# A change to a kernel

A Trainium2 kernel in raw Bass. Each change is traced through the code before it is run; then its result is given, and at the end why.

## The inputs

From the reference program:

~~~python
D_MODEL = 1024
BATCH = 1
SEQ = 256
DEPTH = 2
RMS_EPS = 1e-6
CONV_WIDTH = 4
N_BRANCH = 3
LRU_WIDTH = 1024
LRU_BLOCKS = 16
LRU_BLOCK_DIM = LRU_WIDTH // LRU_BLOCKS
LRU_C = 8.0
GDN_HEADS = 8
GDN_DK = 128
GDN_DV = 128
GDN_QK_WIDTH = GDN_HEADS * GDN_DK
GDN_V_WIDTH = GDN_HEADS * GDN_DV
GDN_CHUNK = 64
RWKV_HEADS = 16
RWKV_HD = 64
RWKV_WIDTH = RWKV_HEADS * RWKV_HD
RWKV_DECAY_RANK = 64
RWKV_ICLR_RANK = 64
RWKV_GATE_RANK = 128
RWKV_GN_EPS = 64e-5
RWKV_SIZES = (RWKV_WIDTH, RWKV_WIDTH, RWKV_WIDTH, RWKV_DECAY_RANK, RWKV_ICLR_RANK, RWKV_GATE_RANK)
RWKV_IN_WIDTH = sum(RWKV_SIZES)
RWKV_OFFSETS = tuple(sum(RWKV_SIZES[:i + 1]) for i in range(len(RWKV_SIZES) - 1))
IN_SIZES = (LRU_WIDTH, LRU_WIDTH, 2 * GDN_QK_WIDTH + GDN_V_WIDTH, GDN_V_WIDTH, GDN_HEADS, GDN_HEADS, RWKV_IN_WIDTH, N_BRANCH * D_MODEL)
IN_WIDTH = sum(IN_SIZES)
IN_OFFSETS = tuple(sum(IN_SIZES[:i + 1]) for i in range(len(IN_SIZES) - 1))
PEER_HEADS = 8
PEER_NKEYS = 128
~~~

The reference program's inputs, by name, type and shape:

~~~text
x: float32 [1, 256, 1024]
norm_mix_w: float32 [2, 1024]
norm_ffn_w: float32 [2, 1024]
final_norm_w: float32 [1024]
w_in: float32 [2, 1024, 12560]
lru_conv_w: float32 [2, 4, 1024]
lru_conv_b: float32 [2, 1024]
lru_w_a: float32 [2, 16, 64, 64]
lru_b_a: float32 [2, 1024]
lru_w_x: float32 [2, 16, 64, 64]
lru_b_x: float32 [2, 1024]
lru_lambda: float32 [2, 1024]
gdn_conv_w: float32 [2, 4, 3072]
gdn_a_log: float32 [2, 8]
gdn_dt_bias: float32 [2, 8]
gdn_norm_w: float32 [2, 128]
rwkv_mu: float32 [2, 3328]
rwkv_w0: float32 [2, 1024]
rwkv_w_up: float32 [2, 64, 1024]
rwkv_a0: float32 [2, 1024]
rwkv_a_up: float32 [2, 64, 1024]
rwkv_g_up: float32 [2, 128, 1024]
rwkv_k_k: float32 [2, 1024]
rwkv_k_a: float32 [2, 1024]
rwkv_r_k: float32 [2, 16, 64]
rwkv_lnx_w: float32 [2, 1024]
rwkv_lnx_b: float32 [2, 1024]
merge_b: float32 [2, 3072]
p_lru: float32 [2, 1024, 1024]
p_gdn: float32 [2, 1024, 1024]
p_rwkv: float32 [2, 1024, 1024]
w_out: float32 [2, 1024, 1024]
peer_wq: float32 [2, 1024, 2048]
peer_keys: float32 [2, 8, 2, 128, 128]
peer_u: float32 [2, 16384, 1024]
peer_v: float32 [2, 16384, 1024]
~~~

## The kernel

This version passes the check below. Parts that the changes do not touch are left out, as marked.

~~~python
import math
from contextlib import ExitStack
import concourse.bass as bass
from concourse import mybir
F32 = mybir.dt.float32
U32 = mybir.dt.uint32
F32R = mybir.dt.float32r
ALU = mybir.AluOpType
ACT = mybir.ActivationFunctionType
AX = mybir.AxisListType
P = 128
T = 256
D = 1024
KT = D // P
NB = T // P
# ... lines 16 to 20 left out
CH = 64
# ... lines 22 to 33 left out
class Steps:
    def __init__(self, sem, book, name, looped):
        self.sem, self.book, self.name, self.looped, self.n = sem, book, name, looped, 0
    def per(self):
        return self.book.get((self.name, "per"), 1)
    def prime(self, engine):
        engine.sem_inc(self.sem, self.per())
    def begin(self):
        self.n = 0
    def one(self, label=None):
        self.n += 1
        if label:
            self.book[self.name, label] = self.n
        return 1
    def end(self):
        self.book[self.name, "per"] = self.n
    def index(self, label):
        assert self.book.get("first") or (self.name, label) in self.book, (self.name, label)
        return self.book.get((self.name, label), 1)
    def at(self, label, i=0):
        return (i + 1) * self.per() + self.index(label) if self.looped else self.index(label)
    def before(self, label, i):
        return i * self.per() + self.index(label)
    def now(self, i=0):
        assert self.n > 0
# ... lines 59 to 63 left out
def _program(nc, ctx, A, out, book):
    def sb(name, shape, dt=F32):
        return ctx.enter_context(nc.sbuf_tensor(name, shape, dt))
# ... lines 67 to 69 left out
    def lsem(name):
        s = sem(name)
        cleared.append(s)
        return s
    def steps(name, looped=False):
        return Steps(lsem(name), book, name, looped)
# ... lines 76 to 78 left out
        at = sum(n for other, n in CONST_COLS[:[x for x, _ in CONST_COLS].index(name)])
# ... lines 80 to 85 left out
    after = const("after")
    gmask = const("gmask", rows=True)
    restart = const("restart")
# ... lines 89 to 95 stand in the diff
            self.at_ = at
        def __call__(self, *shape, dt=F32):
            n = math.prod(shape)
            assert self.at_ + n <= ARENA, (self.at_, n)
            v = arena[:, self.at_:self.at_ + n]
            self.at_ += n
            if dt is not F32:
                v = v.bitcast(dt)
            if len(shape) == 1:
                return v
            names = "abcd"[:len(shape)]
            return v.rearrange(f"p ({' '.join(names)}) -> p {' '.join(names)}", **{k: s for k, s in zip(names[1:], shape[1:])})
    base = Region(0)
    xn = base(KT, T)
    PEER = base.at_
    ya, yb, yc = base(KT, T), base(KT, T), base(KT, T)
    BRANCH = base.at_
# ... lines 113 to 120 left out
    def rmsnorm(tag, w, dst, ahead=None):
        V, E, S, G = steps(tag + "_vec"), steps(tag + "_pe"), steps(tag + "_act"), steps(tag + "_pool")
# ... lines 123 to 126 left out
        scaled = lambda engine, ks: engine.tensor_tensor(dst[:, ks], hw[:, ks], rs.unsqueeze(1).to_broadcast([P, ks.stop - ks.start, T]), ALU.mult)
        with nc.Block() as block:
# ... lines 129 to 133 left out
            def _(v):
# ... lines 135 to 141 left out
                scaled(v, slice(0, VEC)).then_inc(V.sem, V.one())
                v.wait_ge(V.sem, V.now())
            @block.tensor
            def _(te):
                for n, k in enumerate((0, 2, 4, 6)):
# ... lines 147 to 151 left out
            def _(a):
                for k in range(KT // 2, KT, 2):
                    a.activation(sq[:, k:k + 2], h[:, k:k + 2], ACT.Square).then_inc(S.sem, S.one(f"sq{k}"))
                for k in range(KT):
                    a.activation(hw[:, k], h[:, k], ACT.Copy, scale=w[:, k:k + 1]).then_inc(S.sem, S.one("hw"))
# ... lines 157 to 160 left out
            def _(g):
                g.wait_ge(V.sem, V.at("rs"))
                scaled(g, slice(VEC, KT)).then_inc(G.sem, G.one())
                g.wait_ge(G.sem, G.now())
    def project(te, ps, slot, x=None, ks=range(KT)):
        x = xn if x is None else x
# ... lines 167 to 172 stand in the diff
        a.activation(e, e, ACT.Exp, scale=-1.0).then_inc(S.sem, S.one(tag + "_e"))
    def softplus_log(v, V, x, e, z, z2, p, m):
# ... lines 175 to 191 left out
    class Lru:
        def __init__(self, at):
            self.V, self.S, self.E = steps("lru_vec"), steps("lru_act"), steps("lru_pe")
            self.pload = lsem("lru_params")
            r = Region(at)
            self.par = r(KT, len(LRU_COLS))
            self.wax = r(KT, 2, P)
            self.rr, self.ii, self.aa, self.bb = (r(KT, T) for _ in range(4))
            self.small = [r(KT) for _ in range(6)]
            self.c = {n: k for k, n in enumerate(LRU_COLS)}
# ... lines 202 to 278 left out
    halves = (slice(0, CH), slice(CH, P))
    passed = lsem("rwB_passed")
    def invert64_pe(te, E, S, V, G, i, NLM, T_, TT, X, bX, bY, bYT, fill, whole=False):
# ... lines 282 to 287 left out
        for lev in range(1, N_LEVELS):
# ... lines 289 to 291 left out
            te.sem_inc(passed, 1)
# ... lines 293 to 297 left out
            te.sem_inc(passed, 1)
# ... lines 299 to 302 left out
    def invert64_act(a, E, S, i, X, bX, fill):
        for lev in range(1, N_LEVELS):
            a.wait_ge(E.sem, E.at(f"inv{lev}X", i))
            a.activation(X, bX[:, 0:4 * CH].rearrange("p (m c) -> p m c", m=4), ACT.Copy).then_inc(S.sem, S.one(f"inv{lev}X"))
            fill(lev)
    def invert64_vec(v, E, V, i, T_, TT, bY, bYT, fill, whole=None):
        view = lambda b: b[:, 0:4 * CH].rearrange("p (m c) -> p m c", m=4)
        for lev in range(1, N_LEVELS):
# ... lines 311 to 315 left out
            if last and whole is not None:
                for rows in halves:
# ... lines 318 to 321 left out
    gdn_loaded = [lsem(f"gd_tile{s}") for s in range(4)]
    gdn_loaded_g = [lsem(f"gdG_tile{s}") for s in range(4)]
    merge_loaded = [lsem(f"mg_tile{s}") for s in range(4)]
    merge_loaded_out = [lsem(f"wo_tile{s}") for s in range(4)]
    def gdn_tile_a(sp, l, i, s):
        sp.dma_start(ring[:, s % 4, :], A["w_gdn"][l, i, s]).then_inc(gdn_loaded[s % 4], 16)
    def gdn_tile_g(sp, l, i, n):
        sp.dma_start(ring[:, 4 + n, :], A["w_gdn_side"][l, i, n]).then_inc(gdn_loaded_g[n], 16)
    def merge_tile(sp, l, k):
        sp.dma_start(ring[:, k % 4, :], A["p_gdn"][l, k]).then_inc(merge_loaded[k % 4], 16)
    def merge_tile_out(sp, l, k):
        sp.dma_start(ring[:, 4 + k % 4, :], A["w_out"][l, k]).then_inc(merge_loaded_out[k % 4], 16)
    rwkv_loaded = [lsem(f"rw_tile{s}") for s in range(4)]
    rwkv_loaded_f = [lsem(f"rwF_tile{s}") for s in range(5)]
    rwkv_loaded_lora = lsem("rw_lora_tiles")
    F_SLOT = 3
    def rwkv_tile(sp, l, i, s):
        sp.dma_start(ring[:, s, :], A["w_rwkv"][l, i, s]).then_inc(rwkv_loaded[s], 16)
    def rwkv_side_tile(sp, l, i, n):
        sp.dma_start(ring[:, F_SLOT + n, :], A["w_side"][l, i, n]).then_inc(rwkv_loaded_f[n], 16)
    def rwkv_first_tiles(sp, l):
        for s in range(2):
            sp.dma_start(ring[:, 6 + s, :], A["w_rwkv_lora"][l, s]).then_inc(rwkv_loaded_lora, 16)
        for s in range(3):
            rwkv_tile(sp, l, 0, s)
        for n in range(3):
# ... lines 348 to 356 stand in the diff
        r_ = Region(BRANCH)
# ... lines 358 to 364 left out
        Z = r_(3, T)
# ... lines 366 to 373 left out
        AVO = r_(4, P)
# ... lines 375 to 380 stand in the diff
        b2, b3, b4, b5, b6, b7 = banks[2:8]
        ps_in = [banks[s % 2][:, 0:T] for s in range(3)]
        f_bank = [banks[n][:, 0:T] for n in (0, 1, 1, 0, 1)]
# ... lines 384 to 387 left out
        with nc.Block() as block:
            @block.sync
            def _(sp):
# ... lines 391 to 393 left out
                sp.dma_start(small, A["rwkv_up"][l, 0]).then_inc(loaded[3], 16)
# ... lines 395 to 397 left out
                for n in range(3, 5):
# ... lines 399 to 435 stand in the diff
                            te.wait_ge(SF.sem, SF.at("f2", i))
                        elif more:
# ... lines 438 to 448 stand in the diff
                    a.activation(yb[:, i], f_bank[n], ACT.Identity, bias=lru_par[:, i, lc["cb"]:lc["cb"] + 1],
                                 scale=lru_par[:, i, lc["w3"]:lc["w3"] + 1]).then_inc(SF.sem, SF.one("f1"))
                else:
                    a.activation(zg[:, n - 2, i], f_bank[n], ACT.Identity, bias=merge_b[:, n - 2, bass.ds(i, 1)])\
                        .then_inc(SF.sem, SF.one(f"f{n}"))
            def vec_taps(v, i):
                v.wait_ge(SF.sem, SF.at("f1", i))
                for sh in (1, 2, 3):
                    if sh > 1:
                        v.wait_ge(VF.sem, VF.now(i))
                    v.scalar_tensor_tensor(yb[:, i, sh:T], f_bank[1][:, 0:T - sh], lru_par[:, i, 3 - sh:4 - sh],
                                           yb[:, i, sh:T], ALU.mult, ALU.add).then_inc(VF.sem, VF.one(f"tap{sh}"))
            def act_piece(a, i, s):
# ... lines 462 to 468 stand in the diff
                v.scalar_tensor_tensor(Z[:, s, 1:T], ps_in[s][:, 0:T - 1], col(i, "mu_" + "rkv"[s]), Z[:, s, 1:T],
                                       ALU.mult, ALU.add).then_inc(VA.sem, VA.one(f"shift{s}"))
            def pe_body(te, i, more):
                def fill(lev, y):
                    if more:
# ... lines 474 to 482 stand in the diff
                te.wait_ge(V.sem, V.before("y0", i))
# ... lines 484 to 496 left out
                for x, src in enumerate((NBt, KH)):
# ... lines 498 to 503 left out
                te.sem_inc(passed, 1)
                for x, (src, bk) in enumerate(((NBt, (b2, b4)), (KH, (b3, b7)))):
                    for b in range(NB):
                        for hh, hf in ((0, 0), (1, 1), (0, 1), (1, 0)):
                            tok = slice(b * P + hf * CH, b * P + (hf + 1) * CH)
                            mm = te.matmul(bk[hh][rows(hf), b * P:(b + 1) * P].rearrange("p (x c) -> p x c", x=2),
                                           src[rows(hh), tok], KR[rows(hh), b, :, rows(hf)], start=True, stop=True)
                    mm.then_inc(E.sem, E.one(f"g{x}"))
                fill(0, 0)
                fill(0, 1)
                te.wait_ge(S.sem, S.at("BK", i))
                te.wait_ge(V.sem, V.at("TT0", i))
                te.sem_inc(passed, 1)
                for m in range(4):
                    for hf in range(2):
# ... lines 519 to 522 left out
                te.sem_inc(passed, 1)
                for x in range(2):
                    for b in range(NB):
                        for hh in range(2):
                            for hf in range(2):
                                mm = te.matmul(b6[rows(hf), x * T + b * P + hh * HD:x * T + b * P + hh * HD + HD],
# ... lines 529 to 534 stand in the diff
                for q in range(T // CH):
                    b, hf = divmod(q, 2)
                    if q:
# ... lines 538 to 541 left out
                        te.sem_inc(passed, 1)
# ... lines 543 to 552 left out
                    te.sem_inc(passed, 1)
# ... lines 554 to 562 left out
                for b in range(NB):
                    mm = te.transpose(b4[:, b * P:(b + 1) * P], O[:, b], ident)
# ... lines 565 to 585 stand in the diff
                pe_body(te, NI - 1, False)
            def act_body(a, i, more):
# ... lines 588 to 593 stand in the diff
                S.begin()
                a.wait_ge(E.sem, E.at("w", i))
# ... lines 596 to 599 left out
                a.wait_ge(V.sem, V.before("y2", i))
                a.activation(gt, b4[:, 0:T], ACT.Copy).then_inc(S.sem, S.one("gate"))
                a.wait_ge(V.sem, V.at("cm", i))
                a.activation(Pp, cs, ACT.Exp, scale=-DECAY).then_inc(S.sem, S.one("Pp"))
                a.activation(Pm, cm, ACT.Exp, scale=-DECAY).then_inc(S.sem, S.one("Pm"))
# ... lines 605 to 615 stand in the diff
                a.activation(T_, b5[:, 0:4 * CH].rearrange("p (m c) -> p m c", m=4), ACT.Copy).then_inc(S.sem, S.one("invT"))
                a.wait_ge(E.sem, E.at("AV", i))
                a.activation(AVO, b6[:, :].rearrange("p (m c) -> p m c", m=4), ACT.Copy).then_inc(S.sem, S.one("AVO"))
                invert64_act(a, E, S, i, X, b2, fill)
                for q in range(T // CH):
                    a.wait_ge(E.sem, E.at(f"U{q}", i))
                    if q:
                        a.wait_ge(E.sem, E.at(f"O{q - 1}", i))
                    rows = halves[q % 2]
# ... lines 625 to 642 stand in the diff
                    dst = (WA, SG)[s]
                    a.activation(dst, banks[2 + s][:, 0:T], ACT.Copy, scale=lom[:, s:s + 1]).then_inc(S0.sem, S0.one(f"l{s}"))
                a.wait_ge(V0.sem, V0.at("shift1"))
                a.activation(WA[0:64, :], WA[0:64, :], ACT.Tanh).then_inc(S0.sem, S0.one())
                a.activation(SG, SG, ACT.Sigmoid).then_inc(S0.sem, S0.one("SG"))
                SA.prime(a)
# ... lines 649 to 658 stand in the diff
            def vec_body(v, i, more):
# ... lines 660 to 665 stand in the diff
                VF.begin()
                V.begin()
                v.wait_ge(VA.sem, VA.at("shift2", i))
# ... lines 669 to 674 left out
                v.tensor_tensor(cm, cs, sg, ALU.subtract).then_inc(V.sem, V.one("cm"))
# ... lines 676 to 678 left out
                v.tensor_scalar(kf, aa, col(i, "k_a"), col(i, "om_ka"), ALU.mult, ALU.add).then_inc(V.sem, V.one())
                v.wait_ge(V.sem, V.now(i))
# ... lines 681 to 686 stand in the diff
                v.wait_ge(S.sem, S.at("rs", i))
                v.reciprocal(rs, rs).then_inc(V.sem, V.one())
# ... lines 689 to 693 left out
                v.wait_ge(V.sem, V.now(i))
                v.tensor_tensor(NBt, nb, Pi, ALU.mult).then_inc(V.sem, V.one())
# ... lines 696 to 701 stand in the diff
                        v.tensor_tensor(dst[:, 2 * hh:2 * hh + 2].rearrange("p b x c -> p b (x c)"),
                                        bk[hh][:, 0:NB * P].rearrange("p (b c) -> p b c", b=NB),
                                        rmask64.rearrange("p x c -> p (x c)").unsqueeze(1).to_broadcast([P, NB, P]),
                                        ALU.mult).then_inc(V.sem, V.one(f"m{x}{hh}"))
                    if x == 0:
# ... lines 707 to 709 left out
                        v.wait_ge(V.sem, V.now(i))
# ... lines 711 to 716 stand in the diff
                    b, hf = divmod(q, 2)
                    rows = halves[hf]
                    end = Pp[:, q * CH + CH - 1:q * CH + CH]
                    if q:
                        v.wait_ge(E.sem, E.at(f"R{q}", i))
                        v.tensor_tensor(Rs[rows], b5[rows, 0:P], AVO[rows, b], ALU.add).then_inc(V.sem, V.one(f"R{q}"))
                        if q < 3:
                            v.tensor_scalar(SP, St, end, None, ALU.mult).then_inc(V.sem, V.one())
                    if q < 3:
# ... lines 726 to 728 left out
                        if q:
                            v.scalar_tensor_tensor(St, t1, end, SP, ALU.mult, ALU.add).then_inc(V.sem, V.one(f"S{q}"))
                        else:
                            v.tensor_scalar(St, t1, end, None, ALU.mult).then_inc(V.sem, V.one(f"S{q}"))
                    v.wait_ge(E.sem, E.at(f"O{q}", i))
                    v.wait_ge(S.sem, S.at("AVO", i))
# ... lines 735 to 740 stand in the diff
                v.wait_ge(V.sem, V.now(i))
# ... lines 742 to 750 left out
                v.wait_ge(S.sem, S.at("sd", i))
# ... lines 752 to 769 stand in the diff
                v.tensor_scalar(lom, lmu, -1.0, 1.0, ALU.mult, ALU.add).then_inc(V0.sem, V0.one("made"))
# ... lines 771 to 774 left out
                                           ALU.mult, ALU.add).then_inc(V0.sem, V0.one(f"shift{s}"))
# ... lines 776 to 785 stand in the diff
            def pool_body(g, i):
                G.begin()
# ... lines 788 to 791 left out
                G.end()
            @block.gpsimd
            def _(g):
                G.prime(g)
                with g.Fori(0, NI) as i:
                    pool_body(g, i)
    def gdn_phase(l):
        NI = 4
        VA, SA, EA = steps("gdA_vec", True), steps("gdA_act", True), steps("gdA_pe", True)
        V, S, E, G = steps("gdB_vec", True), steps("gdB_act", True), steps("gdB_pe", True), steps("gdB_pool", True)
        VG, EG = steps("gdG_vec", True), steps("gdG_pe", True)
        V0, S0, E0 = steps("gd0_vec"), steps("gd0_act"), steps("gd0_pe")
        loaded, loaded_g, tile_a, tile_g = gdn_loaded, gdn_loaded_g, gdn_tile_a, gdn_tile_g
        pload = lsem("gd_params")
        r_ = Region(BRANCH)
# ... lines 807 to 814 left out
        Z = r_(8, T)
# ... lines 816 to 818 left out
        lru = Lru(r_.at_)
# ... lines 820 to 832 left out
        ks = Z[:, 2:4].rearrange("p h (b c) -> p (h b) c", b=NB)
# ... lines 834 to 836 left out
        with nc.Block() as block:
            @block.sync
            def _(sp):
# ... lines 840 to 844 left out
                for s in range(4, 8):
                    sp.wait_ge(EA.sem, EA.at(f"z{s - 4}", 0))
                    tile_a(sp, l, 0, s)
                with sp.Fori(1, NI) as i:
                    for s in range(4):
                        sp.wait_ge(EA.sem, EA.before(f"z{s + 4}", i))
                        tile_a(sp, l, i, s)
                    for n in range(3):
                        sp.wait_ge(EG.sem, EG.before(f"g{n}", i))
                        tile_g(sp, l, i, n)
                    for s in range(4, 8):
                        sp.wait_ge(EA.sem, EA.at(f"z{s - 4}", i))
                        tile_a(sp, l, i, s)
                    sp.wait_ge(EG.sem, EG.before("g3", i))
                    tile_g(sp, l, i, 3)
                for s in range(4):
                    sp.wait_ge(EA.sem, EA.at(f"z{s + 4}", NI - 1))
                    merge_tile(sp, l, s)
                for n in range(4):
                    sp.wait_ge(EG.sem, EG.at(f"g{n}", NI - 1))
# ... lines 865 to 867 left out
            def pe_piece(te, i, s, parts=range(4), first=False):
                for part in parts:
                    if part == 0:
                        te.wait_ge(loaded[s % 4], 32 * i + 16 * (s // 4) + 16)
                        if s >= 2:
                            te.wait_ge(VA.sem, VA.at(f"tap3_{s - 2}", i))
# ... lines 874 to 876 left out
                    if part == 3:
                        mm.then_inc(EA.sem, EA.one(f"z{s}"))
            def pe_side(te, i, n, more):
                te.wait_ge(loaded_g[n], 16 * i + 16)
                if n == 0:
                    te.wait_ge(SA.sem, SA.at("z7", i))
                elif n == 1:
                    te.wait_ge(VG.sem, VG.before("g3", i))
                elif n == 2:
                    te.wait_ge(VG.sem, VG.at("g0", i))
                elif more:
                    te.wait_ge(SA.sem, SA.at("z6", i + 1))
                else:
                    te.wait_ge(VG.sem, VG.at("g1", i))
                project(te, ps_g[n], 4 + n, (ya, yc)[n // 2]).then_inc(EG.sem, EG.one(f"g{n}"))
# ... lines 892 to 895 left out
            def act_piece(a, i, s):
                if s == 0:
                    a.wait_ge(V.sem, V.before("KN", i))
                    a.wait_ge(E.sem, E.before("vT", i))
                a.wait_ge(EA.sem, EA.at(f"z{s}", i))
                if s < 6:
                    w3 = par[:, 2 * i + s % 2, 4 * (s // 2) + 3:4 * (s // 2) + 4]
                    a.activation(Z[:, s, :], ps_a[s], ACT.Copy, scale=w3).then_inc(SA.sem, SA.one(f"z{s}"))
                else:
                    a.activation(Z[:, s, :], ps_a[s], ACT.Copy).then_inc(SA.sem, SA.one(f"z{s}"))
            def vec_piece(v, i, s):
                if s >= 6:
                    return
                v.wait_ge(SA.sem, SA.at(f"z{s}", i))
                for sh in (1, 2, 3):
                    if sh > 1:
                        v.wait_ge(VA.sem, VA.now(i))
                    tap = 4 * (s // 2) + 3 - sh
                    v.scalar_tensor_tensor(Z[:, s, sh:T], ps_a[s][:, 0:T - sh], par[:, 2 * i + s % 2, tap:tap + 1],
                                           Z[:, s, sh:T], ALU.mult, ALU.add).then_inc(VA.sem, VA.one(f"tap{sh}_{s}"))
            def pe_body(te, i, more):
# ... lines 917 to 924 left out
                te.wait_ge(V.sem, V.before("y", i))
# ... lines 926 to 951 left out
                te.sem_inc(passed, 1)
# ... lines 953 to 1100 left out
            def vec_body(v, i, more):
# ... lines 1102 to 1126 left out
                v.tensor_tensor(KN, ks, rsk, ALU.mult).then_inc(V.sem, V.one())
# ... lines 1128 to 1136 left out
                for x, bk in enumerate((b2, b3)):
                    ps = bk[:, :].rearrange("p (m x c) -> p m x c", m=2, x=2)
# ... lines 1139 to 1148 left out
                for x, bk in enumerate((b2, b3)):
                    ps = bk[:, :].rearrange("p (m x c) -> p m x c", m=2, x=2)
# ... lines 1151 to 1222 left out
    def merge_phase(l):
# ... lines 1224 to 1226 left out
        r_ = Region(BRANCH)
        merged = r_(KT, T)
        with nc.Block() as block:
# ... lines 1230 to 1238 left out
            def _(te):
                E.prime(te)
                with te.Fori(0, 2) as i:
                    E.begin()
                    for s in range(4):
                        te.wait_ge(merge_loaded[s], 16 * i + 16)
                        te.wait_ge(V.sem, V.before(f"t{s}", i))
                        project(te, banks[s][:, 0:T], s, yb).then_inc(E.sem, E.one(f"z{s}"))
                    E.end()
                te.wait_ge(V.sem, V.at("m3", 1))
                E2.prime(te)
                with te.Fori(0, 2) as i:
                    E2.begin()
                    for s in range(4):
                        te.wait_ge(merge_loaded_out[s], 16 * i + 16)
                        te.wait_ge(V2.sem, V2.before(f"h{s}", i))
                        project(te, banks[4 + s][:, 0:T], 4 + s, merged).then_inc(E2.sem, E2.one(f"o{s}"))
                    E2.end()
            @block.vector
            def _(v):
                v.tensor_tensor(zg[:, 0], zg[:, 0], zg[:, 2], ALU.add).then_inc(VS.sem, VS.one("sum"))
                v.wait_ge(VS.sem, VS.at("sum"))
                V.prime(v)
                V2.prime(v)
                with v.Fori(0, 2) as i:
                    V.begin()
# ... lines 1265 to 1271 left out
                    V.end()
                with v.Fori(0, 2) as i:
                    V2.begin()
# ... lines 1275 to 1277 left out
                    V2.end()
# ... lines 1279 to 1285 stand in the diff
    early_in = [lsem(f"tu_in{s}") for s in range(8)]
    kept_in = [lsem(f"gu_in{s}") for s in range(2)]
    u_in = [lsem(f"ex_u_in{s}") for s in range(2)]
    v_in = [lsem(f"ex_v_in{s}") for s in range(2)]
# ... lines 1290 to 1293 left out
    def groups_of(engine, n, scale, per, one):
        with engine.Fori(0, n - 1) as i:
# ... lines 1296 to 1300 left out
    query_loaded = [lsem(f"pq_tile{t}") for t in range(NQ)]
    query_loaded_keys = lsem("pq_keys")
    query_region = Region(PQ.at_)
    query_keys = query_region(NQ, NK)
    query_region.at_ = max(query_region.at_, BRANCH + (2 * KT + 1) * T + 1)
    query_more = query_region(NQ - 8, KT * P)
    def query_tile(t):
        return ring[:, t] if t < 8 else query_more[:, t - 8]
# ... lines 1309 to 1312 left out
    def peer_topk_phase(l):
        V, S, E = steps("tk_vec"), steps("tk_act"), steps("tk_pe")
        SQ, EQ = steps("pq_act", True), steps("pq_pe", True)
        SU, EU = steps("tu_act"), steps("tu_pe")
        r_ = Region(query_region.at_)
# ... lines 1318 to 1333 left out
        with nc.Block() as block:
            @block.vector
            def _(v):
# ... lines 1337 to 1355 left out
                for i in range(NB):
# ... lines 1357 to 1367 left out
                    v.tensor_tensor(gate, best, best[:, :, 0:1].to_broadcast([P, PH, TOPK]), ALU.subtract).then_inc(V.sem, V.one(f"e{i}"))
# ... lines 1369 to 1396 left out
            def _(sp):
                for m in range(EARLY):
# ... lines 1399 to 1402 left out
                    sp.dma_start(ring[:, m % 8], A["u"][l, FIRST_EARLY + m]).then_inc(early_in[m % 8], 16)
# ... lines 1404 to 1406 left out
            def _(a):
# ... lines 1408 to 1413 left out
                def slots_out(i):
                    for n in range(3):
                        a.wait_ge(E.sem, E.at(f"t{n}_{i}"))
                        a.activation(slot_cols[n][:, i * P:(i + 1) * P], banks[4 + n][:, 0:P], ACT.Copy).then_inc(S.sem, S.one(f"c{n}_{i}"))
                SQ.prime(a)
                with a.Fori(0, NB) as b:
                    SQ.begin()
                    for t in range(NQ):
                        a.wait_ge(EQ.sem, EQ.at(f"q{t}", b))
                        a.activation(q[:, t % 2], banks[t % 2][:, 0:P], ACT.Copy).then_inc(SQ.sem, SQ.one(f"q{t}"))
# ... lines 1424 to 1440 left out
            def _(te):
                def score(b, t):
                    te.wait_ge(SQ.sem, SQ.at(f"q{t}", b))
                    g = t // 4
                    if t % 4 == 0:
                        te.wait_ge(SQ.sem, SQ.at(f"s{g - 2}", b) if g > 1 else SQ.before(f"s{g + 2}", b))
# ... lines 1447 to 1477 left out
    def peer_gate_phase(l):
# ... lines 1479 to 1483 left out
        cols = lambda r: (oh2a, oh2a, oh2b, oh2b)[r % 4][:, 4 * (r % 2):4 * (r % 2) + 4]
# ... lines 1485 to 1563 left out
    def peer_expert_phase(l):
# ... lines 1565 to 1567 left out
        H = KT * P // 2
# ... lines 1569 to 1571 left out
        x_high, x_low = lsem("ex_x_high"), lsem("ex_x_low")
# ... lines 1573 to 1580 left out
        half = lambda n: slice(n * H, (n + 1) * H)
# ... lines 1582 to 1584 left out
        with nc.Block() as block:
# ... lines 1586 to 1611 left out
            def _(te):
# ... lines 1613 to 1616 left out
                def with_u(a, r):
                    for k in range(KT):
                        if k % (KT // 2) == 0:
                            te.wait_ge(u_low, FIRST + 2 * (a + r) + 1 + k // (KT // 2))
                        cols = slice(k * P, (k + 1) * P)
# ... lines 1622 to 1762 left out
    with nc.Fori(0, L) as l:
        with nc.sbuf_tensor("zg", [P, 3, KT, T], F32) as zg, nc.sbuf_tensor("ring", [P, 8, KT * P], F32) as ring, \
                nc.sbuf_tensor("made_of_shapes64", [P, 9, CH], F32) as consts64:
# ... lines 1766 to 1771 left out
        with nc.sbuf_tensor("peer_area", [P, 62 * 256], F32):
# ... lines 1773 to 1781 left out
            ring = place("ring2", 19456, 8, KT * P)
# ... lines 1783 to 1818 left out
def host_layout(x, norm_mix_w, norm_ffn_w, final_norm_w, w_in, lru_conv_w, lru_conv_b, lru_w_a,
# ... lines 1820 to 1824 left out
    def tiles(w):
# ... lines 1826 to 1830 left out
    at = 0
# ... lines 1832 to 1882 left out
    for _ in range(2):
# ... lines 1884 to 1892 left out
~~~

## The check

Each version is built for the chip and then run in the instruction-level simulator with its race detector on. The run must end, and the outputs must be finite and agree with the reference within bounds. A version can fail by a data race, a semaphore race, a deadlock, NaN or inf, wrong values, a read of memory that it has not written, or a refusal by the build. The simulator fills memory that was never written with NaN and refuses most reads of bytes that still belong to an earlier tile.

## Change 1, to the kernel above

~~~diff
--- before.py
+++ after.py
@@ -89,7 +89,14 @@
     iota = const("iota")
     norm_w = sb("norm_w", [P, 2 * L + 1, KT])
     ARENA = 32768
+    arena_at = -(-nc.sbuf_base // 32) * 32
     arena = sb("arena", [P, ARENA])
+    MIXER = ARENA - 4 * KT * T
+    def split_pair(name, at, *shape):
+        return nc.alloc_sbuf_tensor_at(name, [P, *shape], F32, offset=arena_at + 4 * at)
+    x_parts = split_pair("x_parts", MIXER, 2, KT, T)
+    w_parts = split_pair("w_parts", MIXER + 2 * KT * T, 2, 2, KT * P)
+    f32r = lambda ap: ap.bitcast(F32R)
     banks = [ctx.enter_context(nc.psum_tensor(f"bank{i}", [P, 512], F32)) for i in range(8)]
     class Region:
         def __init__(self, at):
@@ -167,6 +174,39 @@
         for k in ks:
             mm = te.matmul(ps, ring[:, slot, k * P:(k + 1) * P], x[:, k, :], start=(k == 0), stop=(k == KT - 1))
         return mm
+    class Split:
+        PRIME = 4
+        def __init__(self, name):
+            self.high, self.low, self.used = (lsem(f"{name}_{x}") for x in ("w_high", "w_low", "w_used"))
+        def cols(self, half):
+            return slice(half * KT * P // 2, (half + 1) * KT * P // 2)
+        def round(self, a, raw, n, parity, halves=(0, 1)):
+            for half in halves:
+                a.wait_ge(self.used, 2 * n + half + 1)
+                a.activation(f32r(w_parts[:, 0, parity, self.cols(half)]), raw[:, self.cols(half)], ACT.Copy).then_inc(self.high, 1)
+        def rest(self, v, raw, n, parity, halves=(0, 1)):
+            for half in halves:
+                v.wait_ge(self.high, 2 * n + half + 1)
+                v.tensor_tensor(f32r(w_parts[:, 1, parity, self.cols(half)]), raw[:, self.cols(half)],
+                                w_parts[:, 0, parity, self.cols(half)], ALU.subtract).then_inc(self.low, 1)
+        def free(self, sp, n):
+            sp.wait_ge(self.low, 2 * n + 2)
+        def project(self, te, ps, n, parity, part):
+            if part % 2 == 0:
+                te.wait_ge(self.low, 2 * n + part // 2 + 1)
+            for k in range(2 * part, 2 * part + 2):
+                w_hi, w_lo = (f32r(w_parts[:, x, parity, k * P:(k + 1) * P]) for x in range(2))
+                x_hi, x_lo = (f32r(x_parts[:, x, k]) for x in range(2))
+                te.matmul(ps, w_hi, x_hi, start=(k == 0), stop=False)
+                te.matmul(ps, w_hi, x_lo, start=False, stop=False)
+                mm = te.matmul(ps, w_lo, x_hi, start=False, stop=(k == KT - 1))
+            if part % 2:
+                mm.then_inc(self.used, 1)
+        def done(self, engine, n):
+            engine.wait_ge(self.used, self.PRIME + 2 * n + 2)
+        def skip(self, engine, sem, n, tiles, prime=0):
+            engine.wait_ge(sem, prime + 2 * n)
+            engine.sem_inc(sem, 2 * tiles)
     def softplus_exp(a, S, x, e, tag):
         a.activation(e, x, ACT.Abs).then_inc(S.sem, S.one())
         a.wait_ge(S.sem, S.now())
@@ -348,9 +388,14 @@
             rwkv_side_tile(sp, l, 0, n)
     def rwkv_phase(l):
         NI = KT
-        VA, SA, EA = steps("rwA_vec", True), steps("rwA_act", True), steps("rwA_pe", True)
+        VA, SA = steps("rwA_vec", True), steps("rwA_act", True)
         V, S, E, G = steps("rwB_vec", True), steps("rwB_act", True), steps("rwB_pe", True), steps("rwB_pool", True)
-        VF, SF, EF = steps("rwF_vec", True), steps("rwF_act", True), steps("rwF_pe", True)
+        VF, SF = steps("rwF_vec", True), steps("rwF_act", True)
+        W = Split("rw")
+        x_high, x_low = lsem("rw_x_high"), lsem("rw_x_low")
+        number = {"r": 0, "k": 1, "v": 2, "f0": 6, "f1": 7, "f2": 11, "f3": 12, "f4": 13}
+        tile = lambda what, i: 8 * i + number[what]
+        parity = lambda what: number[what] % 2
         V0, S0, E0 = steps("rw0_vec"), steps("rw0_act"), steps("rw0_pe")
         loaded, loaded_f, wload = rwkv_loaded, rwkv_loaded_f, rwkv_loaded_lora
         pload = lsem("rw_params")
@@ -375,6 +420,7 @@
         Rs, Um, St, SP, t1 = r_(P), r_(P), r_(P), r_(P), r_(P)
         sqo = r_(4, HD)
         mu4, va4 = r_(4), r_(4)
+        assert r_.at_ <= MIXER
         c = {n: k for k, n in enumerate(RWKV_COLS)}
         lc = {n: k for k, n in enumerate(LRU_COLS)}
         cmade = {n: k for k, n in enumerate(RWKV_MADE)}
@@ -399,37 +445,33 @@
                     rwkv_side_tile(sp, l, 0, n)
                 with sp.Fori(1, NI) as i:
                     for s, what in enumerate("rkv"):
-                        sp.wait_ge(EA.sem, EA.before(what, i))
+                        W.free(sp, tile(what, i - 1))
                         rwkv_tile(sp, l, i, s)
                     sp.wait_ge(E.sem, E.before("gate", i))
                     sp.dma_start(small, A["rwkv_up"][l, i]).then_inc(loaded[3], 16)
                     for n in range(5):
-                        sp.wait_ge(EF.sem, EF.before(f"f{n}", i))
+                        W.free(sp, tile(f"f{n}", i - 1))
                         rwkv_side_tile(sp, l, i, n)
                 for s, what in enumerate("rkv"):
-                    sp.wait_ge(EA.sem, EA.at(what, NI - 1))
+                    W.free(sp, tile(what, NI - 1))
                     gdn_tile_a(sp, l, 0, s)
-                sp.wait_ge(EF.sem, EF.at("f0", NI - 1))
+                W.free(sp, tile("f0", NI - 1))
                 gdn_tile_a(sp, l, 0, 3)
                 for n in range(4):
-                    sp.wait_ge(EF.sem, EF.at(f"f{n + 1}", NI - 1))
+                    W.free(sp, tile(f"f{n + 1}", NI - 1))
                     gdn_tile_g(sp, l, 0, n)
             def pe_piece(te, i, j, first=False):
                 s, part = divmod(j, 4)
                 if part == 0:
-                    te.wait_ge(loaded[s], 16 * i + 16)
                     if s == 2:
                         te.wait_ge(VA.sem, VA.at("shift0", i))
                     elif not first:
                         te.wait_ge(*((SF.sem, SF.at("f0", i - 1)) if s == 0 else (VF.sem, VF.at("tap3", i - 1))))
-                mm = project(te, ps_in[s], s, ks=range(2 * part, 2 * part + 2))
-                if part == 3:
-                    mm.then_inc(EA.sem, EA.one("rkv"[s]))
+                W.project(te, ps_in[s], tile("rkv"[s], i), parity("rkv"[s]), part)
             def pe_side(te, i, js, more):
                 for j in js:
                     n, part = divmod(j, 4)
                     if part == 0:
-                        te.wait_ge(loaded_f[n], 16 * i + 16)
                         if n < 2:
                             te.wait_ge(SF.sem, SF.before(f"f{n + 3}", i))
                         elif n == 4:
@@ -438,11 +480,17 @@
                             te.wait_ge(VA.sem, VA.at(f"shift{n - 1}", i + 1))
                         else:
                             te.wait_ge(*((VF.sem, VF.at("tap3", i)) if n == 2 else (SF.sem, SF.at("f0", i))))
-                    mm = project(te, f_bank[n], F_SLOT + n, ks=range(2 * part, 2 * part + 2))
-                    if part == 3:
-                        mm.then_inc(EF.sem, EF.one(f"f{n}"))
+                    W.project(te, f_bank[n], tile(f"f{n}", i), parity(f"f{n}"), part)
+            def act_round(a, i, *whats):
+                for what in whats:
+                    s = "rkv".find(what)
+                    a.wait_ge(loaded[s] if s >= 0 else loaded_f[int(what[1])], 16 * i + 16)
+                    W.round(a, ring[:, s if s >= 0 else F_SLOT + int(what[1])], tile(what, i), parity(what))
+            def vec_rest(v, i, what, halves=(0, 1)):
+                s = "rkv".find(what)
+                W.rest(v, ring[:, s if s >= 0 else F_SLOT + int(what[1])], tile(what, i), parity(what), halves)
             def act_side(a, i, n):
-                a.wait_ge(EF.sem, EF.at(f"f{n}", i))
+                W.done(a, tile(f"f{n}", i))
                 if n == 0:
                     a.activation(ya[:, i], f_bank[n], ACT.Copy).then_inc(SF.sem, SF.one("f0"))
                 elif n == 1:
@@ -462,7 +510,7 @@
                 if s == 0:
                     a.wait_ge(V.sem, V.before("bv", i))
                     a.wait_ge(E.sem, E.before("vT", i))
-                a.wait_ge(EA.sem, EA.at("rkv"[s], i))
+                W.done(a, tile("rkv"[s], i))
                 a.activation(Z[:, s, :], ps_in[s], ACT.Copy, scale=col(i, "om_" + "rkv"[s])).then_inc(SA.sem, SA.one(f"z{s}"))
             def vec_piece(v, i, s):
                 v.wait_ge(SA.sem, SA.at(f"z{s}", i))
@@ -474,9 +522,6 @@
                         pe_piece(te, i + 1, 2 * lev + y)
                 def side(*js):
                     pe_side(te, i, js, more)
-                if more:
-                    EA.begin()
-                EF.begin()
                 E.begin()
                 rows = lambda q: slice(64 * q, 64 * q + 64)
                 te.wait_ge(loaded[3], 16 * i + 16)
@@ -529,6 +574,8 @@
                                                G2[rows(hf), 2 * hh + b, x], Vt[rows(hf), b, hh * HD:(hh + 1) * HD], start=True, stop=True)
                 mm.then_inc(E.sem, E.one("AV"))
                 invert64_pe(te, E, S, V, G, i, NLM, T_, TT, X, b2, b3, b4, fill)
+                if not more:
+                    W.skip(te, W.used, tile("r", NI), 3, W.PRIME)
                 te.wait_ge(V.sem, V.at("inv5TT", i))
                 te.wait_ge(S.sem, S.at("AVO", i))
                 te.sem_inc(passed, 1)
@@ -565,21 +612,17 @@
                 mm.then_inc(E.sem, E.one("yT"))
                 side(19)
                 E.end()
-                EF.end()
-                if more:
-                    EA.end()
             @block.tensor
             def _(te):
                 te.wait_ge(wload, 32)
                 for s in range(2):
                     project(te, banks[2 + s][:, 0:T], 6 + s).then_inc(E0.sem, E0.one(f"lora{s}"))
-                EA.prime(te)
+                te.sem_inc(W.used, W.PRIME)
                 E.prime(te)
-                EF.prime(te)
-                EA.begin()
+                te.wait_ge(x_low, 2)
                 for j in range(12):
                     pe_piece(te, 0, j, first=True)
-                EA.end()
+                W.skip(te, W.used, 3, 3, W.PRIME)
                 te.wait_ge(S0.sem, S0.at("SG"))
                 with te.Fori(0, NI - 1) as i:
                     pe_body(te, i, True)
@@ -588,6 +631,14 @@
                 def fill(n):
                     if more and n in (2, 4):
                         act_piece(a, i + 1, n // 2 - 1)
+                    if n == 1 and more:
+                        act_round(a, i + 1, "v")
+                    if n == 3:
+                        if not more:
+                            W.skip(a, W.high, tile("r", NI), 3)
+                        act_round(a, i, "f2")
+                    if n == 5:
+                        act_round(a, i, "f3")
                 if more:
                     SA.begin()
                 SF.begin()
@@ -605,11 +656,15 @@
                 a.activation(Pi, cs, ACT.Exp, scale=DECAY).then_inc(S.sem, S.one("Pi"))
                 a.wait_ge(V.sem, V.at("rs0", i))
                 a.activation(rs, rs, ACT.Sqrt).then_inc(S.sem, S.one("rs"))
+                if more:
+                    act_round(a, i + 1, "r")
                 a.wait_ge(E.sem, E.at("vT", i))
                 vps = b6[:, 0:2 * P].rearrange("p (b c) -> p b c", b=NB)
                 a.activation(Vt, vps, ACT.Copy).then_inc(S.sem, S.one("Vt"))
                 act_side(a, i, 0)
                 act_side(a, i, 1)
+                if more:
+                    act_round(a, i + 1, "k")
                 a.wait_ge(E.sem, E.at("bkT", i))
                 a.activation(BK, b5[:, :].rearrange("p (m c) -> p m c", m=4), ACT.Copy).then_inc(S.sem, S.one("BK"))
                 a.wait_ge(E.sem, E.at("T0", i))
@@ -625,18 +680,27 @@
                     a.activation(Um[rows], b7[rows, 0:P], ACT.Copy).then_inc(S.sem, S.one(f"U{q}"))
                     if q == 0 and more:
                         act_piece(a, i + 1, 2)
+                    if q == 1:
+                        act_round(a, i, "f4")
                     if q == 2:
                         act_side(a, i, 2)
+                if more:
+                    act_round(a, i + 1, "f0")
                 act_side(a, i, 3)
                 a.wait_ge(V.sem, V.at("var", i))
                 a.activation(va4, va4, ACT.Sqrt).then_inc(S.sem, S.one("sd"))
                 act_side(a, i, 4)
+                if more:
+                    act_round(a, i + 1, "f1")
                 S.end()
                 SF.end()
                 if more:
                     SA.end()
             @block.scalar
             def _(a):
+                for k in range(0, KT, KT // 2):
+                    a.activation(f32r(x_parts[:, 0, k:k + KT // 2]), xn[:, k:k + KT // 2], ACT.Copy).then_inc(x_high, 1)
+                act_round(a, 0, "r", "k")
                 a.wait_ge(V0.sem, V0.at("made"))
                 for s in range(2):
                     a.wait_ge(E0.sem, E0.at(f"lora{s}"))
@@ -649,10 +713,13 @@
                 S.prime(a)
                 SF.prime(a)
                 a.wait_ge(pload, 80)
+                act_round(a, 0, "v")
                 SA.begin()
                 for s in range(3):
                     act_piece(a, 0, s)
                 SA.end()
+                W.skip(a, W.high, 3, 3)
+                act_round(a, 0, "f0", "f1")
                 with a.Fori(0, NI - 1) as i:
                     act_body(a, i, True)
                 act_body(a, NI - 1, False)
@@ -660,6 +727,12 @@
                 def fill(n):
                     if more and n in (2, 4):
                         vec_piece(v, i + 1, n // 2 - 1)
+                    if n == 2 and more:
+                        vec_rest(v, i + 1, "v")
+                    if n == 4:
+                        if not more:
+                            W.skip(v, W.low, tile("r", NI), 3)
+                        vec_rest(v, i, "f2")
                 tt = lambda o, a0, a1, op, label=None: v.tensor_tensor(o, a0, a1, op).then_inc(V.sem, V.one(label))
                 if more:
                     VA.begin()
@@ -681,6 +754,7 @@
                 v.tensor_tensor(kp, Z[:, 1], kf, ALU.mult).then_inc(V.sem, V.one())
                 v.wait_ge(V.sem, V.now(i))
                 v.scalar_tensor_tensor(rk, Z[:, 0], col(i, "r_k"), kp, ALU.mult, ALU.mult).then_inc(V.sem, V.one("rk"))
+                vec_rest(v, i, "f1")
                 two = lambda x: x.rearrange("p (b c) -> p b c", b=NB)
                 v.wait_ge(S.sem, S.at("Pi", i))
                 v.tensor_tensor(KR[:, :, 1], two(Z[:, 0]), two(Pp), ALU.mult).then_inc(V.sem, V.one())
@@ -696,6 +770,8 @@
                 v.tensor_tensor(KH, kp, Pi, ALU.mult).then_inc(V.sem, V.one("KH"))
                 v.wait_ge(E.sem, E.at("bonus", i))
                 v.tensor_tensor(bv, b7[:, 0:T], Z[:, 2], ALU.mult).then_inc(V.sem, V.one("bv"))
+                if more:
+                    vec_rest(v, i + 1, "r")
                 for x, (dst, bk) in enumerate(((G1, (b2, b4)), (G2, (b3, b7)))):
                     v.wait_ge(E.sem, E.at(f"g{x}", i))
                     for hh in range(2):
@@ -711,6 +787,8 @@
                         v.tensor_tensor(TT, TT, ident64.unsqueeze(1).to_broadcast([P, 4, CH]), ALU.add)\
                             .then_inc(V.sem, V.one("TT0"))
                 vec_taps(v, i)
+                if more:
+                    vec_rest(v, i + 1, "k")
                 v.wait_ge(S.sem, S.at("invT", i))
                 invert64_vec(v, E, V, i, T_, TT, b3, b4, fill)
                 for q in range(T // CH):
@@ -735,6 +813,10 @@
                     v.tensor_tensor(O[rows, b], O[rows, b], b3[rows, 0:P], ALU.add).then_inc(V.sem, V.one(f"o{q}"))
                     if q == 0 and more:
                         vec_piece(v, i + 1, 2)
+                    if q == 0:
+                        vec_rest(v, i, "f3")
+                    if q == 2:
+                        vec_rest(v, i, "f4")
                 bc = lambda x: x.unsqueeze(2).to_broadcast([P, 4, HD])
                 v.wait_ge(V.sem, V.now(i))
                 v.tensor_reduce(mu4, O4, AX.X, ALU.add).then_inc(V.sem, V.one())
@@ -752,18 +834,27 @@
                 v.reciprocal(va4, va4).then_inc(V.sem, V.one())
                 v.wait_ge(V.sem, V.now(i))
                 v.tensor_tensor(O4, O4, bc(va4), ALU.mult).then_inc(V.sem, V.one("on"))
+                if more:
+                    vec_rest(v, i + 1, "f0", (0,))
                 v.wait_ge(E.sem, E.at("yT", i))
                 v.tensor_scalar(y, b4[:, 0:T], col(i, "ln_w"), col(i, "ln_b"), ALU.mult, ALU.add).then_inc(V.sem, V.one("y0"))
                 v.wait_ge(V.sem, V.now(i))
                 v.tensor_tensor(y, y, bv, ALU.add).then_inc(V.sem, V.one())
                 v.wait_ge(V.sem, V.now(i))
                 v.tensor_tensor(yc[:, i], y, gt, ALU.mult).then_inc(V.sem, V.one("y2"))
+                if more:
+                    vec_rest(v, i + 1, "f0", (1,))
                 V.end()
                 VF.end()
                 if more:
                     VA.end()
             @block.vector
             def _(v):
+                for n, k in enumerate(range(0, KT, KT // 2)):
+                    v.wait_ge(x_high, n + 1)
+                    v.tensor_tensor(f32r(x_parts[:, 1, k:k + KT // 2]), xn[:, k:k + KT // 2], x_parts[:, 0, k:k + KT // 2], ALU.subtract)\
+                        .then_inc(x_low, 1)
+                vec_rest(v, 0, "r")
                 v.wait_ge(pload, 80)
                 v.tensor_scalar(made[:, :, 0:3], par[:, :, 0:3], -1.0, 1.0, ALU.mult, ALU.add).then_inc(V0.sem, V0.one())
                 v.tensor_scalar(made[:, :, 3], par[:, :, c["k_a"]], -1.0, 1.0, ALU.mult, ALU.add).then_inc(V0.sem, V0.one())
@@ -776,10 +867,14 @@
                 VA.prime(v)
                 V.prime(v)
                 VF.prime(v)
+                vec_rest(v, 0, "k")
+                vec_rest(v, 0, "v")
                 VA.begin()
                 for s in range(3):
                     vec_piece(v, 0, s)
                 VA.end()
+                W.skip(v, W.low, 3, 3)
+                vec_rest(v, 0, "f0")
                 with v.Fori(0, NI - 1) as i:
                     vec_body(v, i, True)
                 vec_body(v, NI - 1, False)
@@ -1279,7 +1374,6 @@
                 v.wait_ge(V2.sem, V2.at("h3", 1))
     PQ = Region(PEER)
     scores = PQ(NB, 2 * PH, NK)
-    f32r = lambda ap: ap.bitcast(F32R)
     GATES = arena[:, :].rearrange("p (j t) -> p j t", t=T)
     EARLY, KEPT, EARLY_FIRST = 16, 16, 4
     FIRST_EARLY = NK - EARLY
~~~

### Trace

1. The hunks, in order.
- Arena: `arena_at`, `MIXER = 32768 - 8192 = 24576`; `x_parts` (4096 floats) and `w_parts` (4096 floats) are placed over the arena's tail; `f32r` is defined earlier and its later definition removed.
- `Split`: semaphores `w_high` (ACT), `w_low` (VectorE), `w_used` (PE); two weight slots chosen by parity, each in two halves.
- `rwkv_phase` header: `EA` and `EF` go; `W`, `x_high`, `x_low`, `number`, `tile`, `parity` come.
- Sync queue: ring slots are freed by `W.free` (`low`) in place of `EA`/`EF`.
- `pe_piece`, `pe_side`: `W.project`, three f32r matmuls per k, into banks 0 and 1.
- `act_round`, `vec_rest`: new work on ACT and VectorE; `act_side`, `act_piece` wait by `W.done`.
- `pe_body`: `W.skip` when `not more`, placed after `invert64_pe`; the prologue primes `used` and skips tiles 3 to 5.
- `act_body`, `vec_body` and their prologues: rounds, rests and skips are inserted.

2. Space. `x_parts` takes 24576..28671 and `w_parts` 28672..32767, exactly the arena's end. The branch region is bounded by `assert r_.at_ <= MIXER`. Its sum needs left-out lines, so it is not formed here.

3. Tile numbers. Per eight: r=8i, k=8i+1, v=8i+2, f0=8i+6, f1=8i+7, and f2, f3, f4 of trip i are 8(i+1)+3, +4, +5. Parities 0,1,0,0,1,1,0,1 equal the number mod 2, so slots alternate properly. ACT's order is r0 k0 v0, skip 3..5, f0 f1, then per trip r k v (of i+1), f2 f3 f4 (of i), f0 f1 (of i+1): ascending. VectorE issues the same sequence, with f1(i) moved to the start of trip i: still ascending.

4. Does the slot guard protect a half? `round` waits `used >= 2n + half + 1`. Primed with 4, `used` reaches 4 + 2(n-2) + half + 1 = 2n + half + 1 when tile n-2's same half has been multiplied. That half is the slot's earlier tenant. `done` waits 4 + 2n + 2, which is tile n fully multiplied. Both counts are right.

5. Ring reuse. `free` waits `low >= 2n + 2`. `rest` reads the raw slot after `high`, which ACT's read increments on completion, so `low` implies that both readers have finished. The removed PE wait on `loaded` is replaced by ACT's `a.wait_ge(loaded[s] ...)`; VectorE inherits it through `high`.

6. Operand legality. Both halves are written through `f32r(...)` views by ACT and VectorE, and read as f32r by PE. The rest's operands are two SBUF tensors starting at partition 0, which raises no quadrant question. All lie in SBUF and the matmul outputs stay in banks 0 and 1.

7. Prologue run. `used`=4 after the prime. r needs 1, 2 and k needs 3, 4. v needs 5, 6, met by r's pieces, whose `low` comes from VectorE's first `vec_rest`. After v, `used` = 4 + 6 = 10; the PE skip waits 10 and adds 6, giving 16. f0 (tile 6) needs 13, 14 and f1 (tile 7) needs 15, 16. `x_low` reaches 2 before the first piece. ACT's skip waits `high >= 6` and adds 6, giving 12; VectorE does the same for `low`. No engine waits on a later action here.

8. A middle trip, i = 3. ACT's v(4), tile 34, at `n == 1` needs r(4), tile 32, multiplied: pieces j=0..3, PE levels 0 and 1. Whether level 1's pieces precede any wait for ACT's later level depends on little, since ACT has already published `inv1X`. f2(3), tile 35, at `n == 3` needs `used` 71 and 72, that is k(4)'s halves: pieces j=4,5 at level 2 and j=6,7 at level 3. PE issues those inside level 3, before it can need level 4 from ACT. f3, tile 36, at `n == 5` needs v(4): pieces 8..11, levels 4 and 5. This trip flows because `pe_piece` runs inside `invert64_pe`'s `fill`.

9. The last trip, i = 7, `more` False. ACT at `n == 3` runs `W.skip(a, W.high, tile("r", NI), 3)`: it waits `high >= 128`, already met by tiles 0..63 (f1(7) is tile 63), and adds 6. Then `act_round(a, i, "f2")` is tile 67, and its first half waits `used >= 2*67 + 1 = 135`.
What can bring `used` to 135? After tiles 0..63, counting the prologue's skip, `used` is at most 4 + 128 = 132. PE's `fill` does nothing, because `if more:` guards the only `pe_piece`. The remaining increment before f2 itself is `W.skip(te, W.used, tile("r", NI), 3, W.PRIME)`, which would make it 138. That line stands after the whole `invert64_pe(...)` call.

10. Can PE get through `invert64_pe` while ACT stands in `fill(3)`? `invert64_act` does, per level, `a.wait_ge(E.sem, ...X)`, the copy of `bX` into `X` with `S.one(f"inv{lev}X")`, then `fill(lev)`. The level-4 and level-5 copies therefore follow the blocked round on ACT's queue, which the Trainium skill's PSUM page describes as strict FIFO. The levels run to 5, as `"inv5TT"` shows. `invert64_pe` takes `S` and `X`; PE cannot read PSUM, so the level's second product must use the SBUF `X` that ACT copies. The exact wait line is left out, yet the dependence follows from the printed arguments and from ACT being the writer of `X`.
So PE at level 4 waits for `inv4X`; ACT waits for `used` 135; the increment to 138 lies behind level 5 on PE's in-order stream. The cycle is closed.

11. Could another engine break it? VectorE only increments `low`, and its own f2 rest at `n == 4` waits for `high` of tile 67, which ACT has not issued. The sync queue increments only load semaphores. `used` is named in no increment but PE's `project`, prime and `skip`. f2's projection itself needs `low` for tile 67, so it cannot help.

12. Remaining places. VectorE's last skip waits `low >= 128`, satisfied by f1(7) at its `vec_rest(v, i, "f1")`. In the loop, f0(i+1) needs f3(i) and f1(i+1) needs f4(i). The positions of the earlier `side` calls are left out.

13. Weighing. Counts, slots and reuse hold for the looped trips. The final peeled trip asks for `used` 135 while at most 132 can exist until PE leaves an inversion that needs ACT. No schedule avoids this, and earlier accesses show no certain fault. The forecast is a deadlock in the last rwkv body.

Verdict before the run: it deadlocks (chance of passing: 5 in 100).

### Result

The version deadlocked.

~~~text
DeadlockException: Deadlock detected!
simulate(): machine quiescent with 11 timeline(s) still parked — deadlock:
  Core 0: PE waits for ACT, ACT waits for PE.
  The program has branches, so an instruction said to be still to come may never run.
  Core 0: PE is stuck at I-1456 (EventSemaphore, just before kernel.py:326): rwB_act (Sem167) is 182 and must be >= 183. ACT I-1655 (EventSemaphore, just before kernel.py:186) adds 21 on each pass of its loop, and ACT is stuck in that loop at I-2067; 42 more instructions would add to it.
  Core 0: ACT is stuck at I-2067 (Activation, kernel.py:186): rw_w_used (Sem174) is 132 and must be >= 135. PE I-473 (EventSemaphore, just before kernel.py:200) adds 4 on each pass of its loop, and PE is stuck in that loop at I-1456; 34 more instructions would add to it.
  Core 0: DVE is stuck at I-2676 (TensorTensor, kernel.py:354): rwB_pe (Sem168) is 341 and must be >= 342. PE I-474 (EventSemaphore, just before kernel.py:200) adds 40 on each pass of it
~~~

## Trying a fix

Steps 9 and 10 found this: ACT holds at `rw_w_used` 132 needing 135, PE at `rwB_act` 182 needing 183, the skip behind `invert64_pe`. The 6 must arrive before PE needs ACT; the prologue skips have no such cycle. The message is cut at DVE.

~~~diff
--- before.py
+++ after.py
@@ -574,7 +574,7 @@
                                                G2[rows(hf), 2 * hh + b, x], Vt[rows(hf), b, hh * HD:(hh + 1) * HD], start=True, stop=True)
                 mm.then_inc(E.sem, E.one("AV"))
-                invert64_pe(te, E, S, V, G, i, NLM, T_, TT, X, b2, b3, b4, fill)
                 if not more:
                     W.skip(te, W.used, tile("r", NI), 3, W.PRIME)
+                invert64_pe(te, E, S, V, G, i, NLM, T_, TT, X, b2, b3, b4, fill)
                 te.wait_ge(V.sem, V.at("inv5TT", i))
                 te.wait_ge(S.sem, S.at("AVO", i))
~~~

The peeled `fill` issues no piece, so the 132 seen inside the inversion already stands for the projections before it. The moved skip can wait for 132 and raise `used` to 138, enough for both f2 and f3; f4 needs f2's 140, as in the loop. Tenants 62 and 63 are multiplied first, so slots stay guarded. The remaining risk is a fault after this body or in the values, which the deadlock hid; that seems modest. Chance of passing: 84 in 100.

The patched version passed the check.

The run confirms that issuing the skip ahead of `invert64_pe` cures the deadlock and that the later rounds and phases, which the deadlock hid, pass in the simulator; the patched version was not run on a chip. The patch adds no wait and gives up no part of the change. A place after `fill(0, 1)` would likely serve too, if the left-out `side` calls stand ahead of it. That f1 is projected before the inversion was read from the stuck count.

## Why change 1 failed

The deciding rule, from the code and the message, is that a wait must not need an increment which its waiter's own later work releases. Before the change PE's projections waited for `loaded` and ACT had no weight rounds inside the inversion, so nothing there waited for `w_used`. A chip would hang too: the Trainium skill's page on debugging hangs lists unsatisfiable semaphore waits as a cause. That is not run.

The trace in hindsight. The forecast was right, and by the real cause, found in steps 9 and 10. Step 10 took PE's dependence on `X` from the arguments, the wait line being left out. The message settles it: a trip's last steps are `inv4X`, `inv5X`, four `U{q}` and `sd`, so the missing fifteenth of 21 is `inv4X`. Step 8's levels also hold: tiles 34, 35 and 36 wait for tiles 32, 33 and 34, whose pieces are j = 0 to 11 at levels 0 to 5. Step 12 left the `side` calls open; the patched version keeps them unchanged and passes. No second fault was named, and none showed.

To carry over. Where a counter is advanced by hand, as in a peeled trip, check that the increment is issued before any wait of its engine that depends on what a consumer does after its own wait for that increment.
